# A change to a kernel

A Trainium2 kernel in raw Bass. Each change is traced through the code before it is run; then its result is given, and at the end why.

## The inputs

From the reference program:

~~~python
D_MODEL = 1024
BATCH = 1
SEQ = 128
DEPTH = 2
DEC_BATCH = 1
DEC_SEQ = 512
PAST_LEN = 128
GRID_W = 64
EPS = 1e-6
F_MIN = 1e-20
CHUNK = 64
H_A = 8
DK_A = 128
DV_A = D_MODEL // H_A
F_A = H_A * DK_A
DVT_A = H_A * DV_A
HGRN_IN = F_A + DVT_A + F_A + F_A + DVT_A
H_B = 4
DK_B = D_MODEL // 2 // H_B
DV_B = D_MODEL // H_B
KT_B = H_B * DK_B
DVT_B = H_B * DV_B
QKV_B = 2 * KT_B + DVT_B
GLA_RANK = 16
GATE_NORM = 16.0
CONV_K = 3
GLA_IN = QKV_B + DVT_B + 2 * GLA_RANK
P_HEADS = 8
N_KEYS = 128
N_EXPERTS = N_KEYS * N_KEYS
P_TOPK = 16
P_QDIM = 256
P_HALF = P_QDIM // 2
PEER_CHUNK = 128
N_A = (DEPTH + 1) // 2
N_B = DEPTH // 2
kernel_name = "hybrid_hgrn2_gla_peer_diffusion_step"
f32 = jnp.float32
_drawn_inputs = setup_inputs
def setup_inputs(seed: int = 0) -> dict:
    key = jax.random.key(seed)
    ks = jax.random.split(key, 26)
    nrm = lambda k, shape, s: jax.random.normal(k, shape, jnp.float32) * s
    return {
        "x_prompt": nrm(ks[0], (BATCH, SEQ, D_MODEL), 1.0),
        "x_sample": nrm(ks[1], (DEC_BATCH, DEC_SEQ, D_MODEL), 1.0),
        "state_hgrn": nrm(ks[2], (DEC_BATCH, N_A, 2, H_A, DK_A, DV_A), 0.5),
        "state_gla": nrm(ks[3], (DEC_BATCH, N_B, 2, H_B, DK_B, DV_B), 1.0),
        "c": nrm(ks[4], (DEC_BATCH, D_MODEL), 1.0),
        "c_ctx": nrm(ks[5], (D_MODEL,), 1.0),
        "ada_w": nrm(ks[6], (DEPTH, D_MODEL, 6 * D_MODEL), 0.5 * D_MODEL ** -0.5),
        "ada_b": nrm(ks[7], (DEPTH, 6 * D_MODEL), 0.02),
        "norm1_w": 1.0 + nrm(ks[8], (DEPTH, D_MODEL), 0.02),
        "norm2_w": 1.0 + nrm(ks[9], (DEPTH, D_MODEL), 0.02),
        "final_norm_w": 1.0 + nrm(ks[10], (D_MODEL,), 0.02),
        "hgrn_w_in": nrm(ks[11], (N_A, D_MODEL, HGRN_IN), D_MODEL ** -0.5),
        "hgrn_lb": nrm(ks[12], (N_A, 2, F_A), 0.5),
        "hgrn_gnorm_w": 1.0 + nrm(ks[13], (N_A, DV_A), 0.02),
        "hgrn_w_out": nrm(ks[14], (N_A, DVT_A, D_MODEL), DVT_A ** -0.5),
        "gla_w_in": nrm(ks[15], (N_B, D_MODEL, GLA_IN), D_MODEL ** -0.5),
        "gla_conv_w": nrm(ks[16], (N_B, CONV_K, CONV_K, QKV_B), 1.0 / CONV_K),
        "gla_w_gate": nrm(ks[17], (N_B, 2, GLA_RANK, KT_B), GLA_RANK ** -0.5),
        "gla_b_gate": nrm(ks[18], (N_B, 2, KT_B), 0.1),
        "gla_gnorm_w": 1.0 + nrm(ks[19], (N_B, DV_B), 0.02),
        "gla_w_out": nrm(ks[20], (N_B, DVT_B, D_MODEL), DVT_B ** -0.5),
        "peer_w_q": nrm(ks[21], (DEPTH, D_MODEL, P_HEADS * P_QDIM), D_MODEL ** -0.5),
        "peer_keys": nrm(ks[22], (DEPTH, P_HEADS, 2, N_KEYS, P_HALF), P_HALF ** -0.5),
        "peer_u": nrm(ks[23], (DEPTH, N_EXPERTS, D_MODEL), D_MODEL ** -0.5),
        "peer_v": nrm(ks[24], (DEPTH, N_EXPERTS, D_MODEL), 0.5),
    }
def setup_inputs(seed=0):
    import zlib
    import numpy as np
    out = dict(_drawn_inputs(seed))
    spreads = {}
    factors = {'state_hgrn': 8.0,
     'state_gla': 5.08,
     'norm2_w': 3.202,
     'final_norm_w': 2.923,
     'hgrn_gnorm_w': 5.205,
     'gla_gnorm_w': 8.0}
    for name, (base, spread) in spreads.items():
        noise = np.random.default_rng([zlib.crc32(name.encode()), seed]).standard_normal(out[name].shape)
        drawn = base * np.exp(spread * noise) if base else spread * noise
        out[name] = __import__('jax').numpy.asarray(drawn.astype(out[name].dtype))
    for name, factor in factors.items():
        out[name] = (out[name] * factor).astype(out[name].dtype)
    return out
~~~

## The kernel

This version passes the check below. Parts that the changes do not touch are left out, as marked.

~~~python
import numpy as np
from contextlib import ExitStack
import concourse.bass as bass
from concourse import mybir
F32 = mybir.dt.float32
F32R = mybir.dt.float32r
BF16 = mybir.dt.bfloat16
U32 = mybir.dt.uint32
I32 = mybir.dt.int32
ALU = mybir.AluOpType
ACT = mybir.ActivationFunctionType
AX = mybir.AxisListType
P = 128
# ... lines 14 to 16 left out
T = TS + TC
NT = T // P
HALF = T // 2
# ... lines 20 to 23 left out
LEVELS = [64, 32, 16, 8, 4, 2, 1]
NL = len(LEVELS)
# ... lines 26 to 33 left out
VEC = {}
def stage_semaphores(nc, stack, suffix):
    made = []
    def sem(name):
        made.append(nc.alloc_semaphore(f"{name}{suffix}"))
        return made[-1]
# ... lines 40 to 43 left out
    return sem
# ... lines 45 to 121 left out
def setup(nc, a, c, xT, x_sp):
    NB = 512
    NBL = 6 * D // NB
    with ExitStack() as s:
        sb = lambda n, sh, dt=F32: s.enter_context(nc.sbuf_tensor(n, sh, dt))
        sem = stage_semaphores(nc, s, "")
# ... lines 128 to 138 left out
        pt = [s.enter_context(nc.psum_tensor(f"pt{i}", [P, 4, P], F32)) for i in range(2)]
        pa = [s.enter_context(nc.psum_tensor(f"pa{i}", [P, 512], F32)) for i in range(2)]
        rows_in, x_in, consts, tr, ev, vecs, cready = (sem(n) for n in
            ("rows_in", "x_in", "consts", "tr", "ev", "vecs", "cready"))
        ada_in = [sem(f"ada_in{i}") for i in range(2)]
        ada_mm, mod_done, x_out, iot, sig, rows_z = (sem(n) for n in
# ... lines 145 to 187 left out
        def _(act):
# ... lines 189 to 191 left out
            for g in range(3 + 10):
                act.wait_ge(tr, g + 1)
                if g < 3:
                    act.activation(c["vec"][:, g * P:(g + 1) * P], pt[g % 2][:, 0, :], ACT.Copy).then_inc(ev, 1)
                else:
                    q = g - 3
                    t, k = q // 2, 4 * (q % 2)
                    act.activation(xT[:, k:k + 4, t * P:(t + 1) * P], pt[g % 2][:, :, :], ACT.Copy).then_inc(ev, 1)
# ... lines 200 to 204 left out
        def _(dve):
# ... lines 206 to 233 left out
            for l in range(DEPTH):
                bias = c["vec"][:, VEC["ada_b"] + 48 * l:VEC["ada_b"] + 48 * l + 48]
# ... lines 236 to 246 left out
        def _(pe):
# ... lines 248 to 250 left out
            for g in range(3 + 10):
                if g >= 2:
                    pe.wait_ge(ev, g - 1)
                if g < 3:
                    last = nc.tensor.transpose(pt[g % 2][:, 0, :], rows[:, g, :], c["ident"][:, :])
                else:
# ... lines 257 to 259 left out
                    for k in range(4):
                        kk = 4 * (q % 2) + k
                        last = nc.tensor.transpose(pt[g % 2][:, k, :], xin[:, q // 2, kk * P:(kk + 1) * P],
                                                   c["ident"][:, :])
                last.then_inc(tr, 1)
            pe.wait_ge(cready, 1)
            for l in range(DEPTH):
                with pe.Fori(0, NBL // 2) as i:
                    for b in range(2):
                        pe.wait_ge(ada_in[b], i * 16 + (16 * (l * NBL // 2) + 16))
                        for n in range(NB // P):
                            for k in range(DC):
                                dst = pa[l][:, bass.ds(i * (4 * NB // P) + (2 * (b * NB // P + n)), 2)]
                                last = nc.tensor.matmul(dst, ada[b][:, k, n * P:(n + 1) * P], cs[:, :, k],
                                                        start=(k == 0), stop=(k == DC - 1))
                        last.then_inc(ada_mm, 1)
def norm(nc, c, h_hi, h_lo, x_sp, layer, which):
    with ExitStack() as s:
        sb = lambda n, sh, dt=F32: s.enter_context(nc.sbuf_tensor(f"{n}_n{layer}{which}", sh, dt))
        sem = stage_semaphores(nc, s, f"_n{layer}{which}")
# ... lines 280 to 283 left out
        ms = [s.enter_context(nc.psum_tensor(f"ms{i}_n{layer}{which}", [P, 512], F32)) for i in range(2)]
        x_in, sq_done, summed, inv, rooted, hi_done, y_done, lo_done = (sem(n) for n in
# ... lines 286 to 293 left out
        def _(act):
# ... lines 295 to 301 left out
            for k in range(DC):
                act.wait_ge(y_done, k + 1)
                act.activation(h_hi[:, k, :], y[k % 2][:, :], ACT.Copy).then_inc(hi_done, 1)
        @block.tensor
        def _(pe):
            for k in range(DC):
                pe.wait_ge(sq_done, k + 1)
                for i, cols in halves():
                    last = nc.tensor.matmul(ms[i][:, 0:HALF], c["ones_d"][:, :], sq[k % 2][:, cols],
                                            start=(k == 0), stop=(k == DC - 1))
                last.then_inc(summed, 1)
        @block.vector
        def _(dve):
# ... lines 315 to 324 left out
            def modulate(k):
                nc.vector.tensor_mul(y[k % 2][:, :], xT[:, k, :], rs[:, :])
                dve.drain()
                for v, cols in parts():
                    nc.vector.tensor_scalar(y[k % 2][:, cols], y[k % 2][:, cols], c["scale_w"][:, k, v:v + 1],
                                            c["mod"][:, layer, sh + k, v:v + 1], ALU.mult, ALU.add)
# ... lines 331 to 338 left out
def split_product(nc, psum, w_hi, w_lo, x_hi, x_lo, cols):
    for k in range(DC):
        for w, x in ((w_hi, x_hi), (w_hi, x_lo), (w_lo, x_hi)):
            last = nc.tensor.matmul(psum, w[:, k, :], x[:, k, cols], start=(k == 0 and w is w_hi and x is x_hi),
                                    stop=(k == DC - 1 and w is w_lo))
    return last
def mixer(nc, a, c, mx, h_hi, h_lo, oT, og_sp, out, layer):
    NV, DV, NCH, TURNS, H = mx.nv, mx.dv, mx.nch, mx.turns, mx.heads
    w_in = a["gla_w_in" if mx.gla else "hgrn_w_in"][0].rearrange("(k p) n -> p k n", p=P)
    s0 = a["state_gla" if mx.gla else "state_hgrn"][0, 0]
    s_new = out[3 if mx.gla else 2][0, 0]
    L, E = len(mx.late), len(mx.early)
# ... lines 351 to 357 stand in the diff
    with ExitStack() as s:
        sb = lambda n, sh, dt=F32: s.enter_context(nc.sbuf_tensor(f"{n}_{tag}", sh, dt))
        sem = stage_semaphores(nc, s, f"_{tag}")
        ps = lambda n, sh: s.enter_context(nc.psum_tensor(f"{n}_{tag}", sh, F32))
        w_raw = [sb(f"w_raw{i}", [P, DC, P]) for i in range(2)]
        w_hi = [sb(f"w_hi{i}", [P, DC, P], F32R) for i in range(2)]
        w_lo = [sb(f"w_lo{i}", [P, DC, P], F32R) for i in range(2)]
        zc = sb("zc", [P, 2, T])
# ... lines 366 to 369 left out
        b2 = sb("b2", [P, 2, T])
        e2 = sb("e2", [P, 2, T])
        kd = sb("kdiag", [P, T])
        v = sb("v", [P, NV, T])
# ... lines 374 to 380 stand in the diff
        pA = [ps(f"pA{i}", [P, NL + 1, P]) for i in range(2)]
        pX = ps("pX", [P, 4, P])
        pO = ps("pO", [P, 4, P])
        (w_hi_done, w_lo_done, proj, copied, f_ready, ln_done, b_ready, pool_diff, e_ready, exp_done, qk_ready,
         ex_ready, turned, turned_out, kv, s_done, att, masked, o_done, o_out, s_in, s_out, og_done, og_out) = (
            sem(n) for n in ("w_hi_done", "w_lo_done", "proj", "copied", "f_ready", "ln_done", "b_ready",
# ... lines 387 to 394 stand in the diff
            lowT = sb("lowT", [P, T])
            wg_in, wg_zero, conv_done = (sem(n) for n in ("wg_in", "wg_zero", "conv_done"))
        block = s.enter_context(nc.Block())
        PRE = 1 if mx.gla else 0
        per_buf = [len([j for j in range(NCH) if j % 2 == b]) for b in range(2)]
        early_buf = [len([j for j in range(L, NCH) if j % 2 == b]) for b in range(2)]
        def column(h, j):
            _, col0, step = mx.chunks[j]
            return h * step + (col0 + (step if j >= L else 0))
# ... lines 404 to 407 left out
        def chunks_done(h, j):
            return h * NCH + (PRE + E + j + 1)
        def turn_of(j):
            return j
        def halves_done(h, turn, i):
            return h * (2 * TURNS) + (2 * (PRE + TURNS - L + turn) + i + 1)
        def before(h, j):
            if j >= 2 and not (isinstance(h, int) and h == -1 and j - 2 < L):
# ... lines 416 to 418 left out
            return -1, NCH - 1 if (NCH - 1) % 2 == j else NCH - 2
        def split_free(h, j):
            last = before(h, j)
            return last if last is None else 1 if last == "low" else chunks_done(h, last[0] * NCH + last[1])
        def used(h, j):
            last = before(h, j)
            return last if last is None else 2 if last == "low" else \
                halves_done(h, last[0] * TURNS + turn_of(last[1]), 1)
        def exponents(tensor_tensor, l):
            m = LEVELS[l]
            nb = T // (2 * m)
            bf, bb, qs, ks = (x.rearrange("p (n h m) -> p n h m", h=2, m=m) for x in
                              (b2[:, 0, :], b2[:, 1, :], ex[:, 0, l, :], ex[:, 1, l, :]))
            rf = bf[:, :, 0, m - 1:m].to_broadcast([P, nb, m])
            rb = bb[:, :, 1, 0:1].to_broadcast([P, nb, m])
            tensor_tensor(qs[:, :, 1, :], bf[:, :, 1, :], rf, ALU.subtract)
            tensor_tensor(ks[:, :, 0, :], rf, bf[:, :, 0, :], ALU.subtract)
            tensor_tensor(qs[:, :, 0, :], bb[:, :, 0, :], rb, ALU.subtract)
            tensor_tensor(ks[:, :, 1, :], rb, bb[:, :, 1, :], ALU.subtract)
        @block.sync
        def _(sp):
            def load(h, j):
                if split_free(h, j) is not None:
                    sp.wait_ge(w_lo_done, split_free(h, j))
                    alone(sp, sp_passed)
                sp.dma_start(w_raw[j % 2][:, :, :], w_in[:, :, bass.ds(column(h, j), P)]) \
                    .then_inc(w_loaded[j % 2], 16)
# ... lines 446 to 449 left out
            def head(h, final):
                sp.wait_ge(o_done, h * NT + 1)
                alone(sp, sp_passed)
                sp.wait_ge(s_out, h * 32 + 32)
                sp.dma_start(S[:, 0, 0, :], s0[0][bass.ds(h, 1)].rearrange("o p v -> p (o v)")).then_inc(s_in, 16)
                sp.dma_start(S[:, 1, 3, :], s0[1][bass.ds(h, 1)].rearrange("o p v -> p (o v)")).then_inc(s_in, 16)
                for j in range(2, NCH):
                    if j < L or not final:
                        load(h, j)
                if mx.gla and not final:
                    sp.wait_ge(proj, halves_done(h, -1, 1))
                    alone(sp, sp_passed)
                    load_gates(h + 1)
                sp.wait_ge(og_done, h + 1)
                sp.dma_start(og_sp[bass.ds(h * NV, NV)].rearrange("n p t -> p n t"), og[:, :, :]).then_inc(og_out, 16)
                sp.wait_ge(s_done, h * 8 + 8)
                for d in range(2):
                    sp.dma_start(s_new[d][bass.ds(h, 1)].rearrange("o p v -> p (o v)"), S[:, d, 4, :]) \
                        .then_inc(s_out, 16)
                if not final:
                    load(h + 1, 0)
                    load(h + 1, 1)
            sp.sem_inc(s_out, 32)
            sp.sem_inc(og_out, 16)
            if mx.gla:
                sp.dma_start(w_raw[0][:, :, :], w_in[:, :, 3104 - P:3104]).then_inc(w_loaded[0], 16)
                sp.wait_ge(wg_zero, 1)
                load_gates(0)
            for j in range(L, NCH):
                load(-1, j)
            load(0, 0)
            load(0, 1)
# ... lines 482 to 487 left out
        def _(pool):
# ... lines 489 to 493 left out
            def head(h, final):
                for j in range(2, min(4, NCH)):
                    if j < L or not final:
                        lo(h, j)
                pool.wait_ge(b_ready, h + 1)
                for l in range(POOL_LEVELS):
                    exponents(pool.tensor_tensor, l)
# ... lines 501 to 512 left out
            for j in range(L, NCH):
# ... lines 514 to 520 left out
        def _(act):
            def hi(h, j):
                b = j % 2
                act.wait_ge(w_loaded[b], loaded_value(h, j))
                if used(h, j) is not None:
                    act.wait_ge(proj, used(h, j))
                act.activation(w_hi[b][:, :, :], w_raw[b][:, :, :], ACT.Copy).then_inc(w_hi_done, 1)
            def next_hi(h, j, final):
                if j + 2 < NCH:
                    if j + 2 < L or not final:
                        hi(h, j + 2)
                elif not final:
                    if NCH % 2 == 0:
                        hi(h + 1, j + 2 - NCH)
# ... lines 535 to 548 stand in the diff
                    d = n - E
                    bg = VEC["b_gate"] + 4 * d
                    copy(g2[:, d, :], L + n, h, ACT.Identity, bias=c["vec"][:, bass.ds(h + (bg + 1), 1)])
                    return
                if mx.gla:
                    copy(zc[:, n, :], L + n, h)
# ... lines 555 to 561 stand in the diff
                    act.wait_ge(og_out, h * 16 + 16)
                copy(og[:, n, :], NV + n, h)
                next_hi(h, NV + n, final)
            def head(h, final):
                if mx.gla:
# ... lines 567 to 571 left out
                    act.activation(b2[:, :, :], b2[:, :, :], ACT.Ln, bias=c["one"][:, 0:1])
                    act.drain().then_inc(ln_done, 1)
                    dests = [k2[:, 0, :], q[:, :], v[:, 0, :], v[:, 1, :]]
                    def sig(j):
                        act.wait_ge(conv_done, h * 4 + (j + 1))
                        act.activation(t2[:, j % 2, :], dests[j], ACT.Sigmoid).then_inc(sig_done, 1)
                    for j in range(2):
                        sig(j)
                        copy(zc[:, j, :], j, h)
                        next_hi(h, j, final)
                    output_gates(h, 0, final)
                    sig(2)
                    output_gates(h, 1, final)
                    act.drain().then_inc(og_done, 1)
                    sig(3)
                else:
                    act.drain()
                    act.activation(k2[:, :, :], g2[:, :, :], ACT.Sigmoid, scale=-1.0)
# ... lines 590 to 595 stand in the diff
                    act.activation(t2[:, :, :], t2[:, :, :], ACT.Ln).then_inc(ln_done, 1)
                    output_gates(h, 0, final)
                    act.drain().then_inc(og_done, 1)
                act.wait_ge(e_ready, h + 1)
# ... lines 600 to 611 stand in the diff
                            act.wait_ge(dve_diff, h * DVE_LEVELS + (l - POOL_LEVELS + 1))
                        act.activation(ex[:, :, l, :], ex[:, :, l, :], ACT.Exp).then_inc(ex_ready, 1)
                    if n < E + mx.extra and not final:
                        early(h, n)
                for t in range(NT):
                    act.wait_ge(o_done, h * NT + (1 + t + 1))
                    act.activation(oT[:, bass.ds(h * NV, NV), t * P:(t + 1) * P],
                                   pO[:, 0:NV, :], ACT.Copy).then_inc(o_out, 1)
            act.sem_inc(o_out, 1)
            if mx.gla:
                act.wait_ge(w_loaded[0], 16)
                act.activation(w_hi[0][:, :, :], w_raw[0][:, :, :], ACT.Copy).then_inc(w_hi_done, 1)
                for i, cols in halves():
                    act.wait_ge(proj, i + 1)
                    act.activation(lowT[:, cols], pp[i][:, 0:HALF], ACT.Copy).then_inc(copied, 1)
            hi(-1, L)
            hi(-1, L + 1)
            for n in range(E + mx.extra):
                early(-1, n)
# ... lines 631 to 634 left out
        def _(dve):
            def conv(h, j, dst, tap0, zsl):
                nc.vector.tensor_scalar(dst, zsl, tap_ap(h, 1, 1, tap0), None, ALU.mult)
# ... lines 638 to 664 left out
            def head(h, final):
                if mx.gla:
# ... lines 667 to 669 left out
                    def silu(j):
                        dve.wait_ge(sig_done, h * 4 + (j + 1))
                        nc.vector.scalar_tensor_tensor(dests[j], dests[j], scales[j], t2[:, j % 2, :],
                                                       ALU.mult, ALU.mult)
                    for j in range(4):
                        dve.wait_ge(copied, halves_done(h, L + j - TURNS if j < 2 else j - 2, 1))
                        conv(h, j, dests[j], where[j], zc[:, j % 2, :])
                        dve.drain().then_inc(conv_done, 1)
                        if j == 0:
# ... lines 679 to 682 left out
                            nc.vector.tensor_scalar(g2[:, :, :], g2[:, :, :], 1.0 / 16.0, None, ALU.mult)
# ... lines 684 to 691 left out
                    nc.vector.tensor_scalar(kd[:, :], k2[:, 0, :], 2.0, None, ALU.mult)
                    nc.vector.tensor_copy(k2[:, 1, :], k2[:, 0, :])
                    dve.drain()
                else:
                    dve.wait_ge(sig_done, h + 1)
                    for d in range(2):
                        oml = c["oml"][:, bass.ds(h + 8 * d, 1)]
                        nc.vector.tensor_scalar(t2[:, d, :], g2[:, d, :], oml, c["lb"][:, bass.ds(h + 8 * d, 1)],
                                                ALU.mult, ALU.add)
                        nc.vector.tensor_scalar(k2[:, d, :], k2[:, d, :], oml, None, ALU.mult)
                    dve.drain()
                    nc.vector.tensor_scalar(t2[:, :, :], t2[:, :, :], F_MIN, None, ALU.max)
                    dve.drain()
                    nc.vector.tensor_scalar(g2[:, :, :], t2[:, :, :], LN_LOW, LN_UP, ALU.is_lt, ALU.mult)
                    dve.drain()
# ... lines 707 to 712 stand in the diff
                    dve.drain()
                    scan(h)
                for d, e in ((0, P - 1), (1, 0)):
                    bv = b2[:, d, :].rearrange("p (n t) -> p n t", t=P)
# ... lines 717 to 725 stand in the diff
                dve.drain()
                for d in range(2):
# ... lines 728 to 744 stand in the diff
                    nc.vector.tensor_mul(ex[:, 0, l, :], ex[:, 0, l, :], q[:, :])
                    for d in range(2):
                        kv_ = k2[:, d, :].rearrange("p (n h m) -> p n h m", h=2, m=m)[:, :, d, :]
                        ks = ex[:, 1, l, :].rearrange("p (n h m) -> p n h m", h=2, m=m)[:, :, d, :]
                        nc.vector.tensor_mul(ks, ks, kv_)
                dve.drain().then_inc(weighted, 1)
                for t in range(NT):
                    dve.wait_ge(att, h * NT + (t + 1))
                    dve.wait_ge(o_done, h * NT + (1 + (t - 1 if t >= 2 else 0)))
                    nc.vector.tensor_mul(am[t % 2][:, :, :], pA[t % 2][:, :, :], c["level_mask"][:, :, :]) \
# ... lines 755 to 759 left out
        def _(pe):
            pe.sem_inc(o_done, 1)
            def free(h, turn, i):
                if not (isinstance(h, int) and h == -1 and PRE == 0 and turn == L):
                    pe.wait_ge(copied, halves_done(h, turn - 1, i))
            def project(h, j):
                pe.wait_ge(w_lo_done, chunks_done(h, j))
                for i, cols in halves():
# ... lines 768 to 774 stand in the diff
                    for d in range(2):
                        for i, cols in halves():
                            free(h, NCH + d, i)
                            nc.tensor.matmul(pp[i][:, 0:HALF], wg[96:128, d, :], lowT[96:128, cols],
                                             start=True, stop=True).then_inc(proj, 1)
# ... lines 780 to 804 stand in the diff
                pe.wait_ge(weighted, h + 1)
                pe.wait_ge(s_done, h * 8 + 8)
                def scores(t):
                    pe.wait_ge(masked, h * NT + (1 + (t - 1 if t >= 2 else 0)))
                    tok = slice(t * P, (t + 1) * P)
                    for l in range(NL):
                        nc.tensor.matmul(pA[t % 2][:, l, :], ex[:, 1, l, tok], ex[:, 0, l, tok], start=True, stop=True)
                    nc.tensor.matmul(pA[t % 2][:, NL, :], kd[:, tok], q[:, tok], start=True, stop=True) \
                        .then_inc(att, 1)
                scores(0)
                for t in range(NT):
# ... lines 816 to 818 left out
                    pe.wait_ge(o_out, h * NT + (1 + t))
                    tok = slice(t * P, (t + 1) * P)
                    for vv in range(NV):
                        dst = pO[:, vv, :]
                        terms = [(tt[:, 10 + t * NV + vv, :], am[t % 2][:, l, :]) for l in range(NL + 1)]
                        if t < NT - 1:
                            terms += [(S[:, d, t, vv * P:(vv + 1) * P], e2[:, d, tok]) for d in range(2)]
                        for n, (lhsT, rhs) in enumerate(terms):
                            last = nc.tensor.matmul(dst, lhsT, rhs, start=(n == 0), stop=(n == len(terms) - 1))
                    last.then_inc(o_done, 1)
            if mx.gla:
# ... lines 830 to 835 stand in the diff
            head(H - 1, True)
def mix_out(nc, a, c, mx, h_hi, h_lo, oT, og_sp, x_sp, layer):
    NV, H = mx.nv, mx.heads
    w_out = a["gla_w_out" if mx.gla else "hgrn_w_out"][0].rearrange("(k p) n -> p k n", p=P)
    gw = VEC["gla_g" if mx.gla else "hgrn_g"]
    with ExitStack() as s:
        sb = lambda n, sh, dt=F32: s.enter_context(nc.sbuf_tensor(f"{n}_mo{layer}", sh, dt))
        sem = stage_semaphores(nc, s, f"_mo{layer}")
        ps = lambda n, sh: s.enter_context(nc.psum_tensor(f"{n}_mo{layer}", sh, F32))
# ... lines 845 to 854 left out
        pp = [ps(f"pp{i}", [P, 512]) for i in range(4)]
        (x_in, og_in, sig_done, silu_done, sq_done, summed, ms_out, inv, rooted, y_done, hi_done, lo_done,
         w_hi_done, w_lo_done, proj, added, x_out) = (sem(n) for n in (
            "x_in", "og_in", "sig_done", "silu_done", "sq_done", "summed", "ms_out", "inv", "rooted", "y_done",
            "hi_done", "lo_done", "w_hi_done", "w_lo_done", "proj", "added", "x_out"))
        w_loaded = [sem(f"w_loaded{i}") for i in range(2)]
# ... lines 861 to 882 left out
        def _(act):
            def hi(b, i):
                act.wait_ge(w_loaded[b], i * 16 + 16)
                act.wait_ge(proj, i * 4 + (2 * b + 2))
                act.activation(w_hi[b][:, :, :], w_raw[b][:, :, :], ACT.Copy).then_inc(w_hi_done, 1)
            act.wait_ge(og_in, 16)
            for k in range(DC):
                if k >= 2:
                    act.wait_ge(silu_done, k - 1)
                act.activation(sg[k % 2][:, :], og[:, k, :], ACT.Sigmoid).then_inc(sig_done, 1)
            for g in range(H):
# ... lines 894 to 899 left out
                for k in range(g * NV, (g + 1) * NV):
                    act.wait_ge(y_done, k + 1)
                    act.activation(h_hi[:, k, :], y[k % 2][:, :], ACT.Copy).then_inc(hi_done, 1)
# ... lines 903 to 906 left out
        def _(pe):
            pe.sem_inc(proj, 4)
            for k in range(DC):
                pe.wait_ge(sq_done, k + 1)
                if k % NV == 0 and k:
                    pe.wait_ge(ms_out, k // NV)
                for i, cols in halves():
                    last = nc.tensor.matmul(ms[i][:, 0:HALF], c["ones_d"][:, :], sq[k % 2][:, cols],
                                            start=(k % NV == 0), stop=(k % NV == NV - 1))
                last.then_inc(summed, 1)
# ... lines 917 to 925 left out
        def _(dve):
            dve.sem_inc(added, 4)
            for k in range(DC):
                dve.wait_ge(sig_done, k + 1)
                nc.vector.tensor_mul(og[:, k, :], og[:, k, :], sg[k % 2][:, :]).then_inc(silu_done, 1)
            for g in range(H):
                dve.wait_ge(summed, (g + 1) * NV)
# ... lines 933 to 949 left out
            with dve.Fori(0, DC // 2) as n:
                for b in range(2):
                    for i in range(2):
                        dve.wait_ge(proj, n * 4 + (4 + 2 * b + i + 1))
                        src = pp[2 * b + i]
# ... lines 955 to 961 left out
def retrieve(nc, a, c, h_hi, h_lo, chosen, layer):
# ... lines 963 to 966 left out
    with ExitStack() as s:
        sb = lambda n, sh, dt=F32: s.enter_context(nc.sbuf_tensor(f"{n}_re{layer}", sh, dt))
        sem = stage_semaphores(nc, s, f"_re{layer}")
        ps = lambda n, sh: s.enter_context(nc.psum_tensor(f"{n}_re{layer}", sh, F32))
# ... lines 971 to 986 left out
        w_hi_done, w_lo_done, proj, q_out, k_turned, k_out, scored, read = (sem(n) for n in
            ("w_hi_done", "w_lo_done", "proj", "q_out", "k_turned", "k_out", "scored", "read"))
        w_loaded = [sem(f"w_loaded{i}") for i in range(2)]
        k_loaded = [sem(f"k_loaded{i}") for i in range(2)]
        dve_passed = sem("dve_passed")
# ... lines 992 to 1011 left out
        def _(act):
            act.sem_inc(k_out, 1)
            act.sem_inc(q_out, 1)
            with act.Fori(0, PH) as h:
                for b in range(2):
                    act.wait_ge(w_loaded[b], h * 16 + 16)
                    act.wait_ge(proj, h * 4 + (2 * b + 2))
                    act.activation(w_hi[b][:, :, :], w_raw[b][:, :, :], ACT.Copy).then_inc(w_hi_done, 1)
                for b in range(2):
                    act.wait_ge(scored, h * 2 + (b + 1))
                    act.wait_ge(k_turned, h * 2 + (2 + b + 1))
                    act.activation(kT[b][:, :], pk[:, :], ACT.Copy).then_inc(k_out, 1)
                    for i, cols in halves():
                        act.wait_ge(proj, h * 4 + (4 + 2 * b + i + 1))
                        act.activation(qT[b][:, cols], pq[i][:, 0:HALF], ACT.Copy).then_inc(q_out, 1)
        @block.tensor
        def _(pe):
# ... lines 1029 to 1031 left out
            with pe.Fori(0, PH) as h:
                for b in range(2):
                    pe.wait_ge(k_loaded[b], h * 16 + 16)
                    pe.wait_ge(k_out, h * 2 + (1 + b))
                    nc.tensor.transpose(pk[:, :], kraw[b][:, :], c["ident"][:, :]).then_inc(k_turned, 1)
                    pe.wait_ge(w_lo_done, h * 2 + (2 + b + 1))
                    for i, cols in halves():
                        pe.wait_ge(q_out, h * 4 + (1 + (2 * b - 1 + i if b else 0)))
                        split_product(nc, pq[i][:, 0:HALF], w_hi[b], w_lo[b], h_hi, h_lo, cols).then_inc(proj, 1)
# ... lines 1041 to 1043 left out
                    for t in range(NT):
                        last = nc.tensor.matmul(pS[b][:, t, :], qT[b][:, t * P:(t + 1) * P], kT[b][:, :],
                                                start=True, stop=True)
                    last.then_inc(scored, 1)
# ... lines 1048 to 1085 left out
def route(nc, c, chosen, gates_dram, layer):
    NCH_ = PH * TOPK
    GROUP = 4
    RING = 4
    PER = GROUP * RING
    with ExitStack() as s:
        sb = lambda n, sh, dt=F32: s.enter_context(nc.sbuf_tensor(f"{n}_ro{layer}", sh, dt))
        sem = stage_semaphores(nc, s, f"_ro{layer}")
        ps = lambda n, sh: s.enter_context(nc.psum_tensor(f"{n}_ro{layer}", sh, F32))
# ... lines 1095 to 1113 left out
        iot, sub_done, exp_done, compared, eqd, summed, gated, tr, tr_out, hot, mm, staged, stored = (sem(n) for n in
# ... lines 1115 to 1131 left out
        def _(dve):
# ... lines 1133 to 1172 left out
            def sums(t):
                for b in range(2):
                    dve.wait_ge(eqd, 2 * t + b + 1)
                    nc.vector.tensor_reduce(found[b][:, t, :], eq[b][:, :, :], AX.X, ALU.add).then_inc(summed, 1)
            compare(0)
            sums(0)
            for t in range(NT):
# ... lines 1180 to 1183 left out
                with dve.Fori(0, P // PER) as i:
                    for g in range(RING):
                        dve.wait_ge(mm, i * RING + (t * (P // GROUP) + g + 1))
                        for u in range(GROUP):
# ... lines 1188 to 1191 left out
                            last = nc.vector.tensor_scalar(second[:, slot, :], iota128[:, :],
                                                           turned[:, 1, bass.ds(col, 1)], None, ALU.is_equal)
                        last.then_inc(hot, 1)
# ... lines 1195 to 1197 left out
        def _(pe):
            pe.sem_inc(mm, RING)
            def turn(t):
# ... lines 1201 to 1204 left out
                for n, src in enumerate((found[0][:, t, :], found[1][:, t, :], gt[:, t].rearrange("p h k -> p (h k)"))):
                    last = nc.tensor.transpose(pt[:, n, :], src, c["ident"][:, :])
                last.then_inc(tr, 1)
            for t in range(NT):
                turn(t)
                with pe.Fori(0, P // PER) as i:
                    for g in range(RING):
                        pe.wait_ge(hot, i * RING + (t * (P // GROUP) + g + 1))
                        pe.wait_ge(staged, i * RING + (t * (P // GROUP) + g + 1))
                        for u in range(GROUP):
                            last = nc.tensor.matmul(pg[g][:, u, :], second[:, g * GROUP + u, :],
                                                    first[:, g * GROUP + u, :], start=True, stop=True)
                        last.then_inc(mm, 1)
        @block.scalar
        def _(act):
# ... lines 1220 to 1222 left out
            def turn_out(t):
                act.wait_ge(tr, t + 1)
                act.activation(turned[:, :, t * P:(t + 1) * P], pt[:, 0:3, :], ACT.Copy).then_inc(tr_out, 1)
            for t in range(NT):
# ... lines 1227 to 1229 left out
                with act.Fori(0, P // PER) as i:
                    for g in range(RING):
                        act.wait_ge(mm, i * RING + (RING + t * (P // GROUP) + g + 1))
                        act.activation(stage[:, :, bass.ds(i * PER + g * GROUP, GROUP)],
                                       pg[g][:, :, :].rearrange("p t i -> p i t"), ACT.Copy).then_inc(staged, 1)
# ... lines 1235 to 1243 left out
def experts(nc, a, c, h_hi, h_lo, x_sp, gates_dram, layer):
# ... lines 1245 to 1248 left out
    with ExitStack() as s:
        sb = lambda n, sh, dt=F32: s.enter_context(nc.sbuf_tensor(f"{n}_ex{layer}", sh, dt))
        sem = stage_semaphores(nc, s, f"_ex{layer}")
        ps = lambda n, sh: s.enter_context(nc.psum_tensor(f"{n}_ex{layer}", sh, F32))
# ... lines 1253 to 1266 left out
        (turned, u_hi_done, u_lo_done, dotted, gelu_done, coef_done, c_hi_done, c_lo_done, v_hi_done, v_lo_done,
         v_mm, added, x_in, x_out, x_added) = (sem(n) for n in (
            "turned", "u_hi_done", "u_lo_done", "dotted", "gelu_done", "coef_done", "c_hi_done", "c_lo_done",
            "v_hi_done", "v_lo_done", "v_mm", "added", "x_in", "x_out", "x_added"))
        u_in, v_in, g_in = ([sem(f"{n}{i}") for i in range(2)] for n in ("u_in", "v_in", "g_in"))
# ... lines 1272 to 1323 left out
        def _(act):
# ... lines 1325 to 1330 left out
            def step(n, r, chunk):
# ... lines 1332 to 1336 left out
                act.activation(v_hi[r % 4][:, :], v_raw[b][:, :], ACT.Copy).then_inc(v_hi_done, 1)
                for i, cols in halves():
# ... lines 1339 to 1341 left out
                    act.activation(coef[b][:, cols], pu[i][:, 0:HALF], ACT.Gelu).then_inc(gelu_done, 1)
                act.wait_ge(coef_done, n + 3)
                act.activation(c_hi[r % 4][:, :], coef[b][:, :], ACT.Copy).then_inc(c_hi_done, 1)
            schedule(act, lambda n: turn_hi(0, 0), step, lambda ch: None)
        @block.vector
        def _(dve):
# ... lines 1348 to 1358 left out
            def accumulate(chunk):
                for g in range(REG):
                    k, i = g // 2, g % 2
                    dve.wait_ge(v_mm, chunk * REG + (2 * REG + g + 1))
                    dst = acc[:, k, i * HALF:(i + 1) * HALF]
                    nc.vector.tensor_add(dst, dst, pv[g % BANKS][:, 0:HALF]).then_inc(added, 1)
# ... lines 1365 to 1386 left out
        def _(pe):
# ... lines 1388 to 1390 left out
            def turn(n, r):
# ... lines 1392 to 1411 left out
            def step(n, r, chunk):
# ... lines 1413 to 1417 left out
                for i, cols in halves():
                    split_product(nc, pu[i][:, 0:HALF], uT_hi[b], uT_lo[b], h_hi, h_lo, cols).then_inc(dotted, 1)
# ... lines 1420 to 1425 left out
            def last(chunk):
# ... lines 1427 to 1430 left out
def finish(nc, c, x_sp, out):
    with ExitStack() as s:
        sb = lambda n, sh, dt=F32: s.enter_context(nc.sbuf_tensor(f"{n}_fi", sh, dt))
        sem = stage_semaphores(nc, s, f"_fi")
        ps = lambda n, sh: s.enter_context(nc.psum_tensor(f"{n}_fi", sh, F32))
# ... lines 1436 to 1441 left out
        x_in, sq_done, summed, inv, rooted, scaled, tr, tr_out, stored = (sem(n) for n in
# ... lines 1443 to 1453 left out
        def _(act):
# ... lines 1455 to 1461 left out
            for n in range(2 * NT):
                act.wait_ge(tr, n + 1)
                act.activation(y[:, n // 2, (n % 2) * 512:(n % 2 + 1) * 512],
                               pt[n % 2][:, :, :].rearrange("p a b -> p (a b)"), ACT.Copy).then_inc(tr_out, 1)
        @block.tensor
        def _(pe):
            for k in range(DC):
                pe.wait_ge(sq_done, k + 1)
                for i, cols in halves():
                    last = nc.tensor.matmul(ms[i][:, 0:HALF], c["ones_d"][:, :], sq[k % 2][:, cols],
                                            start=(k == 0), stop=(k == DC - 1))
                last.then_inc(summed, 1)
            pe.wait_ge(scaled, 1)
            for n in range(2 * NT):
                if n >= 2:
                    pe.wait_ge(tr_out, n - 1)
                for k in range(4):
                    last = nc.tensor.transpose(pt[n % 2][:, k, :],
                                               xT[:, 4 * (n % 2) + k, (n // 2) * P:(n // 2 + 1) * P], c["ident"][:, :])
                last.then_inc(tr, 1)
# ... lines 1482 to 1512 left out
~~~

## The check

Each version is built for the chip and then run in the instruction-level simulator with its race detector on. The run must end, and the outputs must be finite and agree with the reference within bounds. A version can fail by a data race, a semaphore race, a deadlock, NaN or inf, wrong values, a read of memory that it has not written, or a refusal by the build. The simulator fills memory that was never written with NaN and refuses most reads of bytes that still belong to an earlier tile.

## Change 1, to the kernel above

~~~diff
--- before.py
+++ after.py
@@ -351,7 +351,7 @@
     POOL_LEVELS = 3
     DVE_LEVELS = NL - POOL_LEVELS
     NTR = 10 + NT * NV
-    NG = (NTR + 3) // 4
+    NG = (NTR + 7) // 8
     KVR = 4 // NV
     WITH_STATE = [(0, 0), (0, 1), (0, 2), (0, 4), (1, 3), (1, 2), (1, 1), (1, 4)]
     tag = "gla" if mx.gla else "hgrn"
@@ -374,7 +374,7 @@
         og = sb("og", [P, NV, T])
         ex = sb("ex", [P, 2, NL, T])
         am = [sb(f"am{i}", [P, NL + 1, P]) for i in range(2)]
-        tt = sb("tt", [P, NG * 4, P])
+        tt = sb("tt", [P, NTR, P])
         S = sb("S", [P, 2, NT, DV])
         ebl = sb("ebl", [P, 2, NT])
         pp = [ps(f"pp{i}", [P, 512]) for i in range(2)]
@@ -387,8 +387,8 @@
                              "pool_diff", "e_ready", "exp_done", "qk_ready", "ex_ready", "turned", "turned_out",
                              "kv", "s_done", "att", "masked", "o_done", "o_out", "s_in", "s_out", "og_done",
                              "og_out"))
-        weighted, dve_diff, sig_done, sp_passed, act_passed = (sem(n) for n in
-            ("weighted", "dve_diff", "sig_done", "sp_passed", "act_passed"))
+        weighted, dve_diff, sig_done, q_sig_done, sp_passed, act_passed = (sem(n) for n in
+            ("weighted", "dve_diff", "sig_done", "q_sig_done", "sp_passed", "act_passed"))
         w_loaded = [sem(f"w_loaded{i}") for i in range(2)]
         if mx.gla:
             wg = sb("wg", [P, 2, P])
@@ -535,14 +535,12 @@
                     elif j == NCH - 1:
                         hi(h + 1, 0)
                         hi(h + 1, 1)
-            def copy(dst, turn, h, func=ACT.Copy, also=None, bias=None):
+            def copy(dst, turn, h, func=ACT.Copy, bias=None):
                 for i, cols in halves():
                     act.wait_ge(proj, halves_done(h, turn, i))
                     if bias is not None:
                         alone(act, act_passed)
                     kw = {"bias": bias} if bias is not None else {}
-                    if also is not None:
-                        act.activation(also[:, cols], pp[i][:, 0:HALF], ACT.Sigmoid)
                     act.activation(dst[:, cols], pp[i][:, 0:HALF], func, **kw).then_inc(copied, 1)
             def early(h, n):
                 if mx.gla and n >= E:
@@ -555,7 +553,7 @@
                 elif n < 2:
                     copy(g2[:, n, :], L + n, h)
                 else:
-                    copy(zc[:, 0, :], L + n, h, also=zc[:, 1, :])
+                    copy(zc[:, 0, :], L + n, h)
                 next_hi(h, L + n, False)
             def output_gates(h, n, final):
                 if n == 0:
@@ -590,6 +588,7 @@
                     act.drain()
                     act.activation(g2[:, :, :], g2[:, :, :], ACT.Sigmoid)
                     act.drain().then_inc(sig_done, 1)
+                    act.activation(zc[:, 1, :], zc[:, 0, :], ACT.Sigmoid).then_inc(q_sig_done, 1)
                     copy(v[:, 0, :], 0, h)
                     next_hi(h, 0, final)
                     act.wait_ge(f_ready, h + 1)
@@ -600,12 +599,14 @@
                 act.activation(e2[:, :, :], b2[:, :, :], ACT.Exp)
                 act.activation(t2[:, :, :], t2[:, :, :], ACT.Exp)
                 act.drain().then_inc(exp_done, 1)
+                if not final:
+                    early(h, 0)
                 for g in range(NG):
-                    n = min(4, NTR - 4 * g)
+                    n = min(8, NTR - 8 * g)
                     act.wait_ge(turned, h * NG + (g + 1))
-                    act.activation(tt[:, 4 * g:4 * g + n, :], pX[:, 0:n, :], ACT.Copy).then_inc(turned_out, 1)
-                for n in range(4):
-                    for l in range(2 * n, min(2 * n + 2, NL)):
+                    act.activation(tt[:, 8 * g:8 * g + n, :], pA[g % 2][:, 0:n, :], ACT.Copy).then_inc(turned_out, 1)
+                for n, levels in ((1, (0, 1, 2)), (2, (3, 4, 5, 6)), (3, ())):
+                    for l in levels:
                         if l < POOL_LEVELS:
                             act.wait_ge(pool_diff, h * POOL_LEVELS + (l + 1))
                         else:
@@ -707,6 +708,7 @@
                     nc.vector.scalar_tensor_tensor(t2[:, :, :], g2[:, :, :], 1.0, t2[:, :, :], ALU.add, ALU.mult)
                     dve.drain().then_inc(f_ready, 1)
                     nc.vector.tensor_add(kd[:, :], k2[:, 0, :], k2[:, 1, :])
+                    dve.wait_ge(q_sig_done, h + 1)
                     nc.vector.tensor_mul(q[:, :], zc[:, 0, :], zc[:, 1, :])
                     dve.wait_ge(ln_done, h + 1)
                     nc.vector.scalar_tensor_tensor(g2[:, :, :], g2[:, :, :], LN_FIX, t2[:, :, :], ALU.mult, ALU.add)
@@ -717,9 +719,6 @@
                     nc.vector.tensor_tensor(t2[:, d, :].rearrange("p (n t) -> p n t", t=P),
                                             bv[:, :, e:e + 1].to_broadcast([P, NT, P]), bv, ALU.subtract)
                 dve.drain().then_inc(e_ready, 1)
-                for l in range(POOL_LEVELS, NL):
-                    exponents(nc.vector.tensor_tensor, l)
-                    dve.drain().then_inc(dve_diff, 1)
                 dve.wait_ge(exp_done, h + 1)
                 for d, e in ((0, P - 1), (1, 0)):
                     nc.vector.tensor_copy(ebl[:, d, :], e2[:, d, :].rearrange("p (n t) -> p n t", t=P)[:, :, e])
@@ -728,17 +727,20 @@
                     nc.vector.tensor_mul(e2[:, d, :], e2[:, d, :], q[:, :])
                     nc.vector.tensor_mul(t2[:, d, :], t2[:, d, :], k2[:, d, :])
                 dve.drain().then_inc(qk_ready, 1)
+                for l in range(POOL_LEVELS, NL):
+                    exponents(nc.vector.tensor_tensor, l)
+                    dve.drain().then_inc(dve_diff, 1)
                 dve.wait_ge(s_in, h * 32 + 32)
                 for i, (d, t) in enumerate(WITH_STATE):
                     dve.wait_ge(kv, h * 8 + (i // KVR + 1) * KVR)
                     r = (i % KVR) * NV
+                    update = (pX, pO)[i // KVR % 2][:, r:r + NV, :].rearrange("p a b -> p (a b)")
                     if t == NT - 1:
-                        nc.vector.tensor_copy(S[:, d, t, :], pX[:, r:r + NV, :].rearrange("p a b -> p (a b)"))
+                        nc.vector.tensor_copy(S[:, d, t, :], update)
                     else:
                         nxt = t + 1 if d == 0 else t - 1
                         nc.vector.scalar_tensor_tensor(S[:, d, nxt, :], S[:, d, t, :], ebl[:, d, t:t + 1],
-                                                       pX[:, r:r + NV, :].rearrange("p a b -> p (a b)"),
-                                                       ALU.mult, ALU.add)
+                                                       update, ALU.mult, ALU.add)
                     dve.drain().then_inc(s_done, 1)
                 for l, m in enumerate(LEVELS):
                     dve.wait_ge(ex_ready, h * NL + (l + 1))
@@ -768,7 +770,7 @@
                     free(h, j, i)
                     split_product(nc, pp[i][:, 0:HALF], w_hi[j % 2], w_lo[j % 2], h_hi, h_lo, cols).then_inc(proj, 1)
             def project_early(h):
-                for j in range(L, NCH):
+                for j in range(L + 1, NCH):
                     project(h, j)
                 if mx.gla:
                     pe.wait_ge(wg_in, h * 32 + 64)
@@ -780,25 +782,28 @@
             def head(h, final):
                 for j in range(L):
                     project(h, j)
+                if not final:
+                    project(h, L)
                 pe.wait_ge(qk_ready, h + 1)
                 for g in range(NG):
-                    if g:
-                        pe.wait_ge(turned_out, h * NG + g)
-                    for r in range(min(4, NTR - 4 * g)):
-                        n = 4 * g + r
+                    if g >= 2:
+                        pe.wait_ge(turned_out, h * NG + (g - 1))
+                    for r in range(min(8, NTR - 8 * g)):
+                        n = 8 * g + r
                         if n < 10:
                             src = t2[:, n // NT, (n % NT) * P:(n % NT + 1) * P]
                         else:
                             t, vv = (n - 10) // NV, (n - 10) % NV
                             src = v[:, vv, t * P:(t + 1) * P]
-                        last = nc.tensor.transpose(pX[:, r, :], src, c["ident"][:, :])
+                        last = nc.tensor.transpose(pA[g % 2][:, r, :], src, c["ident"][:, :])
                     last.then_inc(turned, 1)
                 pe.wait_ge(turned_out, h * NG + NG)
+                pe.wait_ge(o_out, h * NT + 1)
                 for i, (d, t) in enumerate(WITH_STATE):
-                    if i >= KVR and i % KVR == 0:
-                        pe.wait_ge(s_done, h * 8 + i)
+                    if i >= 2 * KVR and i % KVR == 0:
+                        pe.wait_ge(s_done, h * 8 + (i - KVR))
                     r = (i % KVR) * NV
-                    nc.tensor.matmul(pX[:, r:r + NV, :], tt[:, d * NT + t, :],
+                    nc.tensor.matmul((pX, pO)[i // KVR % 2][:, r:r + NV, :], tt[:, d * NT + t, :],
                                      tt[:, 10 + t * NV:10 + t * NV + NV, :], start=True, stop=True).then_inc(kv, 1)
                 if not final:
                     project_early(h)
@@ -830,6 +835,7 @@
                 pe.wait_ge(w_lo_done, 1)
                 for i, cols in halves():
                     split_product(nc, pp[i][:, 0:HALF], w_hi[0], w_lo[0], h_hi, h_lo, cols).then_inc(proj, 1)
+            project(-1, L)
             project_early(-1)
             with pe.Fori(0, H - 1) as h:
                 head(h, False)
~~~

### Trace

1. Hunks in order.
 - `NG` goes from groups of 4 to groups of 8.
 - `tt` shrinks to `NTR` slots.
 - A semaphore `q_sig_done` is added.
 - `copy` loses `also`, so the HGRN `early(h, 2)` writes only `zc[:, 0, :]`.
 - ACT issues the sigmoid of `zc[:, 0, :]` into `zc[:, 1, :]` after `sig_done`.
 - ACT runs `early(h, 0)` right after `exp_done`, ahead of the `turned` copies. Those copies now read `pA[g % 2]` eight slots at a time. The levels are regrouped with early 1, 2, 3.
 - DVE waits on `q_sig_done` before the `q` product.
 - The DVE `exponents` loop moves after `qk_ready`.
 - State updates read `pX` and `pO` in turn.
 - On PE, `project(h, L)` moves before `qk_ready`, transposes go to `pA`, kv matmuls go to `pX`/`pO`, with a new `o_out` wait. The prologue gains `project(-1, L)`.

2. Sizes. T = 640, NT = 5. HGRN has NV = 1, NTR = 15, NG = 2, with groups of 8 and 7. GLA has NV = 2, NTR = 20, NG = 3, with groups of 8, 8 and 4. The last slot is 14 or 19, inside `tt`. `pA[i]` is 8·128·4 = 4096 bytes, two banks. Each transpose output is 512 bytes, inside one bank. Nothing overflows.

3. Are the `pA` banks free for transposes? Their earlier readers are the DVE `am` products of head h-1. The output matmuls of head h-1 read `am`. Within a head, GLA g = 2 reuses `pA[0]` after `turned_out >= 3h + 1`, which is the copy of group 0. `scores` starts after `turned_out >= h * NG + NG`, so all copies have left `pA`.

4. kv banks. HGRN has KVR = 4: i = 0..3 in `pX`, 4..7 in `pO`, no reuse within a head. GLA has KVR = 2: i = 4 reuses `pX` after `s_done >= 8h + 2`, i = 6 reuses `pO` after `8h + 4`. DVE waits `kv` for the whole group before it reads a bank. ACT's read of `pO` in head h-1 is closed by `pe.wait_ge(o_out, h * NT + 1)`, given the initial `act.sem_inc(o_out, 1)`. The later output matmuls follow `s_done >= 8h + 8`. Both banks are guarded.

5. `q_sig_done`. `zc[:, 0, :]` is written by ACT in `early(h-1, 2)`. Two `act.drain()` calls stand before the new sigmoid, and DVE waits `h + 1` before reading both halves. The previous head's read of `zc[:, 1, :]` precedes its `e_ready`, which ACT waited on. GLA does not use this semaphore.

6. `exponents` moved on DVE. It reads `b2` and writes `ex` levels 3 to 6. ACT waits `dve_diff` per level as before, after the `turned` copies. DVE needs nothing from those copies to reach this loop, since `exp_done` comes earlier. The four increments per head remain.

7. Does `early(h, 0)` overwrite live data? In HGRN it writes `g2[:, 0, :]`; after `e_ready` the printed DVE lines read `b2`, `e2`, `t2`, `k2`, `q` and not `g2`. In GLA it writes `zc[:, 0, :]`, whose last reader is conv j = 2; `sig(2)` and `sig(3)` waited `conv_done` up to 4h + 4. The data is safe.

8. Can `early(h, 0)` finish in HGRN? L = 2, NCH = 5. Its copy waits `proj` for turn 2. PE issues `project(h, 2)` before `qk_ready`, and `hi(h, 2)` was issued after the `v` copy by `next_hi(h, 0, final)`. Pool's `lo(h, 2)` stands before `b_ready`. Then `next_hi(h, 2, False)` gives `hi(h, 4)`, whose load SP issues in `for j in range(2, NCH)`, once `w_lo_done` covers chunk 2. That load precedes SP's `og_done` and `s_done` waits. HGRN goes through.

9. Same question for GLA. NV = 2: chunks 0, 1 are copied into `zc`, chunks 2, 3 are output gates, so L = 4. The early chunks go to `zc[:, n, :]`, a two-slot buffer, and E = 2, so NCH = 6. For h = 0, `early(0, 0)` copies turn 4. PE's `project(0, 4)` needs `hi(0, 4)`, issued by the first output gate, and `lo(0, 4)`, whose place in Pool's left-out lines is not shown. Granting that, the copy ends and `next_hi(h, L + n, False)` is called with j = 4.

10. In `next_hi`, `j + 2 < NCH` is 6 < 6, false. The `elif not final` branch with `NCH % 2 == 0` calls `hi(h + 1, j + 2 - NCH)`, which is `hi(1, 0)`. Its first line of effect is `act.wait_ge(w_loaded[b], loaded_value(h, j))` for the load of head 1's chunk 0. Who issues that load, and when?

11. SP's `head` issues `load(h + 1, 0)` only at its end, after `sp.wait_ge(s_done, h * 8 + 8)`. For h = 0 that is `s_done >= 8`. DVE's eight `s_done` increments need `kv`. PE issues kv matmuls only after `pe.wait_ge(turned_out, h * NG + NG)`, that is 3. ACT makes the `turned_out` increments in the loop `for g in range(NG)`, which now stands after `early(h, 0)` in ACT's own queue.

12. The cycle: ACT waits on `w_loaded[0]` in `hi(1, 0)`; SP waits on `s_done`; DVE waits on `kv`; PE waits on `turned_out`; ACT has not reached the copies. Could another load fill `w_loaded[0]`? On buffer 0, SP has issued the low-rank load, (-1, 4), (0, 0), (0, 2) and (0, 4). Each has its own split, and the sixth belongs to (1, 0). `loaded_value` is in left-out lines, but a value met by five loads would let ACT split head 0's chunk 4 again. The ACT queue is strict FIFO by the Trainium skill's PSUM page, so the copies cannot pass the wait.

13. Was the older order free of this? There `early(h, 0)` followed all `turned` copies, so PE and DVE reached `s_done` 8h + 8 and SP could load. The move alone closes the loop. The prologue differs: `early(-1, 0)` calls `hi(0, 0)`, whose load SP issues unconditionally.

14. Weighing: the HGRN layer should run through, with its new PSUM reuse guarded. The GLA mixer should stop in its first non-final head on every schedule. No race or wrong value was found that is met earlier. The forecast is a deadlock among ACT, SP, DVE and PE.

Verdict before the run: it deadlocks (chance of passing: 4 in 100).

### Result

The version deadlocked.

~~~text
DeadlockException: Deadlock detected!
simulate(): machine quiescent with 15 timeline(s) still parked — deadlock:
  Core 0: ACT waits for SP, SP waits for DVE, DVE waits for PE, PE waits for ACT.
  The program has branches, so an instruction said to be still to come may never run.
  Core 0: ACT is stuck at I-16053 (FusedRegOps, just before kernel.py:527): w_loaded0_gla (Sem130) is 80 and must be >= 96. SP I-7867 (DMACopy, kernel.py:444) adds 16 on each pass of its loop, and SP is stuck in that loop at I-7928; 3 more instructions would add to it.
  Core 0: SP is stuck at I-7928 (DMACopy, kernel.py:467): s_done_gla (Sem115) is 0 and must be >= 8. DVE I-8816 (Drain, just before kernel.py:742) would add 1, but comes 1 instruction after I-8815, where DVE is stuck; 15 more instructions would add to it.
  Core 0
~~~

## Trying a fix

Steps 9 to 13 found this: ACT needs w_loaded0_gla >= 96 with 80 present, and SP needs s_done_gla >= 8 with 0. The message is cut after SP. One repair is to put the split of head h + 1's chunk 0 behind the `turned_out` copies; the copy itself can stay early, since ACT already got past it.

~~~diff
--- before.py
+++ after.py
@@ -601,9 +601,14 @@
                 act.drain().then_inc(exp_done, 1)
                 if not final:
-                    early(h, 0)
+                    if mx.gla:
+                        copy(zc[:, 0, :], L, h)
+                    else:
+                        early(h, 0)
                 for g in range(NG):
                     n = min(8, NTR - 8 * g)
                     act.wait_ge(turned, h * NG + (g + 1))
                     act.activation(tt[:, 8 * g:8 * g + n, :], pA[g % 2][:, 0:n, :], ACT.Copy).then_inc(turned_out, 1)
+                if mx.gla and not final:
+                    next_hi(h, L, False)
                 for n, levels in ((1, (0, 1, 2)), (2, (3, 4, 5, 6)), (3, ())):
                     for l in levels:
~~~

With `turned_out` complete, PE issues the kv matmuls, DVE brings `s_done` to 8h + 8 without needing ACT again, and SP loads head h + 1's chunk 0 before ACT needs it. The order and number of `hi` and `copied` increments stay the same, and HGRN is untouched. The remaining risk is a GLA fault that the stop hid, for instance in Pool's left-out order or in the shared banks. The printed waits cover the reuse of `pA`, `pX` and `pO`, so a pass is likely. Chance of passing: 88 in 100.

The patched version passed the check.

The run confirms that the ring is gone and that no second fault stood behind it in the simulator; the patched version was not run on a chip. The patch cures the fault. GLA keeps the early copy of turn 4 and gives up only the early split of the next head's chunk 0, which again follows the `turned_out` copies. HGRN keeps the whole move. The load of head h + 1's chunk 0 need not land before ACT reaches `hi(h + 1, 0)`, as the text before the run had it: ACT may stand there in its wait on `w_loaded`, but no increment that the load needs comes later in ACT's queue.

## Why change 1 failed

The deciding rule is that a wait in an in-order queue must not need an increment that the same queue makes later. It comes from the code's waits and the Trainium skill's PSUM page, where the ScalarE queue is strict FIFO. Before the change, `early(h, 0)` followed every `turned` copy, so `s_done` could reach 8h + 8 and free SP's load while ACT waited for it. A chip would hang too (not run).

The trace in hindsight. The forecast was right. One count is off: step 5 names two `act.drain()` calls before the new sigmoid, and the HGRN branch has three, the last of them raising `sig_done`; its conclusion stands. Steps 10 to 12 decide the case and hold, and step 13 names what protected the older order. Its word "unconditionally" is wrong for the prologue: `load(0, 0)` first waits on `w_lo_done` for the split of chunk (-1, 4), which shares buffer 0. ACT has issued `hi(-1, 4)` before `early(-1, 0)`, so that wait closes no ring. Step 9 granted `lo(0, 4)` from Pool's left-out lines; ACT being stuck in the later `hi(1, 0)` settles that the copy of turn 4 had its `proj` counts. Step 12 leaned on the left-out `loaded_value`, which the printed 96 confirms. Step 3 leaned on left-out lines for the wait on `masked`; the pass of the patched version agrees with it.

To carry over. When work is moved earlier on an in-order engine queue, follow every wait inside the called helpers, prefetches for the next iteration included, and check that no awaited load sits behind a semaphore that this engine's later instructions must feed.
